# A change to a kernel

A Trainium2 kernel in raw Bass. Each change is traced through the code before it is run; then its result is given, and at the end why.

## The inputs

From the reference program:

~~~python
D_MODEL = 2048
BATCH = 1
SEQ = 512
DEPTH = 1
ATT_HEADS = 16
ATT_KV_HEADS = 2
HEAD_DIM = 64
ATT_WIDTH = ATT_HEADS * HEAD_DIM
KV_WIDTH = ATT_KV_HEADS * HEAD_DIM
WINDOW = 128
ATT_BLOCK = 128
ROT_DIM = HEAD_DIM // 4
ROPE_THETA = 500000.0
SSD_HEADS = 16
SSD_HEAD_DIM = 64
SSD_WIDTH = SSD_HEADS * SSD_HEAD_DIM
SSD_GROUPS = 2
SSD_STATE = 128
CONV_WIDTH = 4
SSD_CHUNK = 128
XBC_WIDTH = SSD_WIDTH + 2 * SSD_GROUPS * SSD_STATE
MIX_WIDTH = ATT_WIDTH + SSD_WIDTH
OFF_Q = ATT_WIDTH
OFF_K = OFF_Q + KV_WIDTH
OFF_V = OFF_K + KV_WIDTH
OFF_Z = OFF_V + SSD_WIDTH
OFF_XBC = OFF_Z + XBC_WIDTH
IN_WIDTH = OFF_XBC + SSD_HEADS
N_KEYS = 128
N_EXPERTS = N_KEYS * N_KEYS
PEER_HEADS = 8
PEER_KEY_DIM = 128
PEER_TOPK = 16
PEER_BLOCK = 128
ALPHA = (2.0 * DEPTH) ** 0.25
BETA = (8.0 * DEPTH) ** -0.25
LN_EPS = 1e-5
N_MOD = 6
kernel_name = "hymba_swa_ssd_peer_deepnorm_adaln"
_drawn_inputs = setup_inputs
def setup_inputs(seed: int = 0) -> dict:
    key = jax.random.key(seed)
    ks = jax.random.split(key, 24)
    f32 = jnp.float32
    nrm = lambda k, shape, s: jax.random.normal(k, shape, f32) * s
    half = PEER_KEY_DIM // 2
    dt0 = jnp.exp(jax.random.uniform(ks[7], (DEPTH, SSD_HEADS), f32, math.log(1e-3), math.log(1e-1)))
    dt_bias = dt0 + jnp.log(-jnp.expm1(-dt0))
    return {
        "x": nrm(ks[0], (BATCH, SEQ, D_MODEL), 1.0),
        "c": nrm(ks[1], (BATCH, D_MODEL), 1.0),
        "positions": jnp.broadcast_to(jnp.arange(SEQ, dtype=jnp.int32), (BATCH, SEQ)),
        "w_ada": nrm(ks[2], (DEPTH, D_MODEL, N_MOD * D_MODEL), 0.1 * D_MODEL ** -0.5),
        "b_ada": nrm(ks[3], (DEPTH, N_MOD * D_MODEL), 0.01),
        "w_in": nrm(ks[4], (DEPTH, D_MODEL, IN_WIDTH), D_MODEL ** -0.5),
        "conv_w": nrm(ks[5], (DEPTH, CONV_WIDTH, XBC_WIDTH), CONV_WIDTH ** -0.5),
        "conv_b": nrm(ks[6], (DEPTH, XBC_WIDTH), 0.01),
        "dt_bias": dt_bias,
        "a_log": jnp.log(jax.random.uniform(ks[8], (DEPTH, SSD_HEADS), f32, 1.0, 16.0)),
        "d_skip": 1.0 + nrm(ks[9], (DEPTH, SSD_HEADS), 0.01),
        "ssd_norm_w": 1.0 + nrm(ks[10], (DEPTH, SSD_WIDTH), 0.01),
        "attn_sinks": nrm(ks[11], (DEPTH, ATT_HEADS), 0.5),
        "w_out": nrm(ks[12], (DEPTH, MIX_WIDTH, D_MODEL), BETA * MIX_WIDTH ** -0.5),
        "ln1_g": 1.0 + nrm(ks[13], (DEPTH, D_MODEL), 0.01),
        "ln1_b": nrm(ks[14], (DEPTH, D_MODEL), 0.01),
        "peer_wq": nrm(ks[15], (DEPTH, D_MODEL, PEER_HEADS, PEER_KEY_DIM), D_MODEL ** -0.5),
        "peer_k1": nrm(ks[16], (DEPTH, N_KEYS, half), half ** -0.5),
        "peer_k2": nrm(ks[17], (DEPTH, N_KEYS, half), half ** -0.5),
        "peer_u": nrm(ks[18], (DEPTH, N_EXPERTS, D_MODEL), D_MODEL ** -0.5),
        "peer_v": nrm(ks[19], (DEPTH, N_EXPERTS, D_MODEL), BETA),
        "ln2_g": 1.0 + nrm(ks[20], (DEPTH, D_MODEL), 0.01),
        "ln2_b": nrm(ks[21], (DEPTH, D_MODEL), 0.01),
    }
def setup_inputs(seed=0):
    import zlib
    import numpy as np
    out = dict(_drawn_inputs(seed))
    spreads = {}
    factors = {'conv_b': 2.738,
     'd_skip': 4.076,
     'ssd_norm_w': 3.553,
     'attn_sinks': 7.692,
     'ln2_g': 5.741,
     'ln2_b': 5.526}
    for name, (base, spread) in spreads.items():
        noise = np.random.default_rng([zlib.crc32(name.encode()), seed]).standard_normal(out[name].shape)
        drawn = base * np.exp(spread * noise) if base else spread * noise
        out[name] = __import__('jax').numpy.asarray(drawn.astype(out[name].dtype))
    for name, factor in factors.items():
        out[name] = (out[name] * factor).astype(out[name].dtype)
    return out
~~~

## The kernel

This version passes the check below. Parts that the changes do not touch are left out, as marked.

~~~python
import math
from contextlib import ExitStack
import concourse.bass as bass
from concourse import mybir
P = 128
D = 2048
KT = D // P
S = 512
TB = S // P
HEADS, HD = 16, 64
KV = 2
GH = HEADS // KV
# ... lines 13 to 21 left out
PH, PK = 8, 16
NKEY = 128
PICKS = PH * PK
ALPHA = 2.0 ** 0.25
EPS = 1e-5
NEG = -1.0e30
DB = TB - 1
DT = DB * P
GT = 4
# ... lines 31 to 40 stand in the diff
F32R = mybir.dt.float32r
I32 = mybir.dt.int32
U32 = mybir.dt.uint32
ALU = mybir.AluOpType
ACT = mybir.ActivationFunctionType
AX = mybir.AxisListType.X
K = 1024
HT = 0
WIN = 8 * K
# ... lines 50 to 52 left out
WT = 22 * K
# ... lines 54 to 59 left out
RAW = GM + 2 * GT * DT
GEL = RAW + RAWS * UNIT
OUT4 = GEL + 2 * DT
RING = OUT4 + TB * D
SPREAD = 14 * K
STAGE = QZ
PARTS = 26 * K
WP, UP, HP = 2 * 2 * GT * DT, 2 * 2 * UNIT, 2 * KT * DT
LATE = PARTS + WP + UP + HP
# ... lines 69 to 73 left out
assert YLOW + KT * S <= LATE
assert RING + 2 * D <= 20 * K and LATE >= PARTS
class Steps:
    def __init__(self, engine, semaphore, base=0, held=None):
        self.engine, self.semaphore, self.base, self.held, self.n = engine, semaphore, base, held, 0
    def __call__(self, instruction):
        self.n += 1
        instruction.then_inc(self.semaphore, 1)
        self.engine.wait_ge(self.semaphore, self.base + self.n)
        if self.held is not None:
            self.engine.sem_inc(self.held, 1)
def over(ap, axis, n):
    wide = ap.unsqueeze(axis)
    shape = list(wide.shape)
    shape[axis] = n
    return wide.to_broadcast(shape)
class Group:
    def __init__(self, kind, c, p=None):
# ... lines 92 to 98 stand in the diff
        return at if self.p is None else self.p * (2 * times) + at
    def unit(self, j):
# ... lines 101 to 106 stand in the diff
    def tiles_at(self, j):
        if self.kind == "start":
            return [(i, due) for i in range(GT) for due in ("made", "high", "low")]
# ... lines 110 to 116 stand in the diff
        return due
    def steps(self):
        return range(max(len(self.units), 1))
def stream(engine, group):
    group(Group("start", 0))
    group(Group("ahead", 1))
# ... lines 123 to 129 stand in the diff
def decoder_layer(nc, x_rows, x_cols, c_cols, pos_cols, w_ada, b_ada_cols, w_slices, conv_w, conv_b,
                  dt_bias, a_log, d_skip, norm_w, sinks, w_out, ln1_g, ln1_b, w_q, keys, u_units, u_tab, v_tab,
                  ln2_g, ln2_b, out):
    with ExitStack() as ctx:
        def sb(name, shape, dt=F32):
            return ctx.enter_context(nc.sbuf_tensor(name, shape, dt))
        def sem(name):
            return ctx.enter_context(nc.semaphore(name))
        taken = {}
        def at(off, *dims, base=None):
            n = math.prod(dims)
            flat = (arena if base is None else base)[:, off:off + n]
            if len(dims) == 1:
                return flat
            names = "abcd"[:len(dims)]
            return flat.rearrange(f"p ({' '.join(names)}) -> p {' '.join(names)}", **dict(zip(names[1:], dims[1:])))
        def place(region, off, *dims):
            start = taken.get(region, off)
            taken[region] = start + math.prod(dims)
            return at(start, *dims)
# ... lines 150 to 154 left out
        iota = sb("iota", [P, NKEY])
# ... lines 156 to 177 left out
        with ExitStack() as first:
            def early(name, shape, dt=F32):
                return first.enter_context(nc.sbuf_tensor(name, shape, dt))
# ... lines 181 to 191 left out
        with nc.sbuf_tensor("arena", [P, ARENA], F32) as arena:
# ... lines 193 to 201 left out
        ps = ctx.enter_context(nc.psum_tensor("ps", [P, 8, 512], F32))
# ... lines 203 to 233 left out
        assert taken["b"] <= XCONV
# ... lines 235 to 247 left out
        assert taken["c"] <= QZ
        y_t = at(HT, KT, S, base=below_parts)
        wt = at(WT, 4, 1024, base=below_parts)
        g1b, sc2b, sh2b = (at(WIN + i * D, D) for i in range(3))
        h2 = at(WIN + 3 * D, TB, D)
        tmp2 = at(SPARE, D)
        x1 = at(QZ, TB, D)
        ln1gb, ln1bb = (at(LN1 + i * D, D) for i in range(2))
        late = LATE
        ids = place("d", late, TB, PICKS).bitcast(U32)
        gates = place("d", late, TB, PICKS)
# ... lines 259 to 266 stand in the diff
        sc = at(HT, 2, PH, NKEY)
        cand = at(HT + 4 * K, PH, PK, PK)
        hits = at(HT + 6 * K, PH, PK, PK)
        q8 = at(WIN, PH, S)
        top_v = place("e", WIN + 4 * K, 2, PH, PK)
        top_i = place("e", WIN + 4 * K, 2, PH, PK).bitcast(U32)
        top_f = place("e", WIN + 4 * K, 2, PH, PK)
        rest = at(HT + 6 * K, 2, PH, NKEY)
        pair_v = place("e", WIN + 4 * K, PH, PK)
        pair_i = place("e", WIN + 4 * K, PH, PK).bitcast(U32)
        part_u = place("e", WIN + 4 * K, 2, PH, PK).bitcast(U32)
        part_f = place("e", WIN + 4 * K, 2, PH, PK)
# ... lines 279 to 285 stand in the diff
        pre_gel = at(SPREAD + 4 * OH * NKEY + 3 * DT, 2, DT)
        assert SPREAD + 4 * OH * NKEY + 5 * DT <= 20 * K and STAGE + 2 * NKEY * TG <= PARTS + WP
        pre_raw = wt
        raw = at(RAW, RAWS, UNIT, base=below_parts)
        gel = at(GEL, 2, DT, base=below_parts)
        h2_t_dense = h2_t[:, :, 0:DT]
        out4 = at(OUT4, TB, D)
        acc_v = out4[:, DB, :]
        h2_now = h2[:, DB, :]
        ring = [at(o, D) for o in (RING, RING + D, WT, WT + D)]
        assert RING + 2 * D <= WIN + 3 * D + DB * D
        g2b = at(GM, D)
        x1_back = at(PARTS + WP + UP, TB, D)
        ln2gb, ln2bb = (at(PARTS + WP + UP + (TB + i) * D, D) for i in range(2))
# ... lines 300 to 337 left out
        (dt_in, dt_log, a_exp, block_in, qt_ps, kb_ps, cb_ps, xs_ps, q_ready, xs_ready, kv_ready, lg_done, lg_read, mx_ready,
# ... lines 339 to 344 left out
         y_ready, out_done, z_done, held, idx_held, var_ready, root_ready) = map(sem, names.split())
        wt_full = [sem(f"wt_full{i}") for i in range(4)]
        ring_full = [sem(f"ring_full{i}") for i in range(SLOTS)]
# ... lines 348 to 355 left out
        def _(sp):
# ... lines 357 to 361 left out
            def ada_tiles(m):
                for k in range(KT):
                    if not (isinstance(m, int) and k < 4):
                        sp.wait_ge(ada_used, m * KT + k - 3)
                    sp.dma_start(ada[:, k % 4, :], w_ada[k * P:(k + 1) * P, bass.ts(m, D)]).then_inc(ada_full[k % 4], 16)
# ... lines 367 to 370 left out
            def weights(slot, what):
                sp.dma_start(wt[:, slot, :], what).then_inc(wt_full[slot], 16)
# ... lines 373 to 381 left out
            with sp.Fori(1, 8) as i:
                for slot in range(4):
                    sp.wait_ge(wout_split, i * 4 + (slot - 3))
                    weights(slot, w_out[bass.ds(i * 4 + slot, 1), :, :].rearrange("a p n -> (a p) n"))
            for slot in range(4):
                sp.wait_ge(wout_split, 29 + slot)
                weights(slot, w_q[slot, :, :])
            with sp.Fori(1, 4) as i:
                for slot in range(4):
                    sp.wait_ge(wt_used, i * 4 + (slot - 3))
# ... lines 392 to 394 left out
            def store_gates(m):
                for n in range((m - 1) * P // TG, m * P // TG):
                    sp.wait_ge(g_staged, 2 + (n + 1) * TG // 4)
                    sp.dma_start(gates_out[:, n, :, :], stage[:, n % 2, :, :]).then_inc(g_stored[n % 2], 16)
            sp.wait_ge(q_ps, PH)
            sp.sem_inc(pre_split, RAWS)
# ... lines 401 to 414 left out
            for i in range(2):
                sp.wait_ge(g_stored[i], 16 * (1 + DT // TG // 2))
                sp.wait_ge(acts_stored[i], 16 * (1 + AHEAD * GT // 2))
            sp.wait_ge(x1_stored, 16)
            def read_back(g, i):
                if not (g.kind == "start" and i < 2):
                    sp.wait_ge(w_ready, g.val(GT, i - 1))
                sp.dma_start(gel[:, i % 2, :], acts_out[bass.ds(g.val(GT, i), 1), :, :].rearrange("a p n -> (a p) n"))\
                    .then_inc(gel_full[i % 2], 16)
            def group(g):
                if g.kind != "last":
                    if not (g.kind == "start" or g.second):
                        sp.wait_ge(w_made, g.val(GT, -GT))
                    buf = g.c % 2
                    sp.dma_start(gm[:, buf, :, :], gates_out[:, :, bass.ds(g.val(GT), GT), :].rearrange("p a b c -> p a (b c)"))\
                        .then_inc(gm_full[buf], 16)
                if g.kind == "start":
                    for i in range(GT):
                        read_back(g, i)
                for j, (table, i, half) in enumerate(g.units):
                    if g.kind == "ahead" and j % 2 == 0:
                        read_back(g, j // 2)
                    slot = j % RAWS
                    if g.second and j < RAWS:
                        continue
                    sp.wait_ge(unit_split, g.unit(j - RAWS + 1))
                    if table == "u":
                        what = u_units[bass.ds(g.val(2 * GT, 2 * i + half), 1), :, :]
                    else:
                        what = v_tiles[bass.ds(g.val(GT, i - GT), 1), :, half * UNIT:(half + 1) * UNIT]
                    sp.dma_start(raw[:, slot, :], what.rearrange("a p n -> (a p) n")).then_inc(raw_full[slot], 16)
            stream(sp, group)
            sp.wait_ge(unit_used, Group("last", GROUPS).unit(0))
# ... lines 448 to 455 left out
        def _(pool):
            for slot in range(2):
                pool.dma_start(win_raw[slot], w_slices[slot, :, :, :]).then_inc(win_full[slot], 16)
# ... lines 459 to 478 left out
            def win_low(i, more):
                for slot in range(2):
                    for j in range(2):
                        pool.wait_ge(win_high, i * 4 + (2 * slot + j + 1))
                        nc.gpsimd.tensor_tensor(win_parts[:, j, 1, :], win_raw[slot][:, j, :], win_parts[:, j, 0, :].bitcast(F32), ALU.subtract)\
                            .then_inc(win_split, 1)
                    if more:
                        pool.wait_ge(win_split, i * 4 + (2 * slot + 2))
                        pool.sem_inc(win_held, 1)
                        pool.dma_start(win_raw[slot], w_slices[bass.ds(i * 2 + (slot + 2), 1), :, :, :].rearrange("a p k n -> (a p) k n"))\
                            .then_inc(win_full[slot], 16)
            with pool.Fori(0, KT // 4) as i:
# ... lines 491 to 493 left out
            with pool.Fori(KT // 4, SLICES * KT // 4 - 1) as i:
                win_low(i, True)
            win_low(SLICES * KT // 4 - 1, False)
            with pool.Fori(0, 2 * KT // 4) as i:
# ... lines 498 to 501 left out
            for m in range(TB):
                with pool.Fori(0, WIN_PAIRS) as i:
                    for j in range(4):
                        pool.wait_ge(pre_high, i * 4 + (m * WIN_UNITS + j + 1))
# ... lines 506 to 536 stand in the diff
                pool.wait_ge(y_normed, m + 1)
                nc.gpsimd.tensor_tensor(row, row, ln2gb, ALU.mult).then_inc(y_gained, 1)
                pool.wait_ge(y_gained, m + 1)
                nc.gpsimd.tensor_tensor(row, row, ln2bb, ALU.add).then_inc(y_ready, 1)
        @block.scalar
        def _(act):
            own = Steps(act, act_own)
            act.wait_ge(c_loaded, 16)
            nc.scalar.activation(c_act[:, :], c_tmp[:, :], ACT.Exp, scale=-1.0).then_inc(c_exp, 1)
# ... lines 546 to 548 left out
            act.sem_inc(proj_bank_free, 4)
# ... lines 550 to 554 left out
            def slice_parts(s, copied):
                win_high_part(s, 0)
                for m in range(4):
                    act.wait_ge(proj_done, s * 4 + (m - 3))
                    cols, to = copied(m)
                    nc.scalar.activation(to, ps[:, m, 0:cols], ACT.Copy).then_inc(proj_bank_free, 1)
# ... lines 561 to 594 left out
            def roots(n):
# ... lines 596 to 598 left out
                nc.scalar.activation(root[:, :], root[:, :], ACT.Exp, scale=-0.5).then_inc(root_ready, 1)
            def exps(b, u):
                act.wait_ge(mx_ready, b * 4 + (u + 1))
                nc.scalar.activation(es[:, u % 2, :], es[:, u % 2, :], ACT.Exp)
                for i in range(4):
                    row = lg[:, u % 2, i // 2, i % 2, :]
# ... lines 605 to 609 left out
            with act.Fori(0, TB) as b:
# ... lines 611 to 630 left out
                nc.scalar.activation(y_t[:, 0:8, bass.ts(b, P)], wide(0, 8, P), ACT.Copy).then_inc(yt_act, 1)
# ... lines 632 to 642 left out
            for i, row in enumerate((g1b, sc2b, sh2b)):
                act.wait_ge(row_ps, i + 1)
                nc.scalar.activation(row, wide(4 * (i % 2), D), ACT.Copy).then_inc(row_ready, 1)
            act.wait_ge(y_split, 2)
            act.sem_inc(wout_used, 2)
# ... lines 648 to 664 left out
            act.sem_inc(g_stored[0], 16)
            act.sem_inc(g_stored[1], 16)
            act.wait_ge(x1_stored, 16)
            def scores(m):
                act.wait_ge(sc_ps, m + 1)
                if m:
                    act.wait_ge(sc_used, m)
                nc.scalar.activation(sc, wide(0, 2, PH, NKEY), ACT.Copy).then_inc(sc_ready, 1)
            def gates_by_expert(m):
                with act.Fori(0, P // (2 * TG)) as i:
# ... lines 675 to 681 stand in the diff
                def gelu(i, b):
                    tiles = i * 2 + (m * 2 * WIN_PAIRS + b + 1)
                    act.wait_ge(pre_used, i * 4 + (m * WIN_UNITS + 2 * b + 2 + 2))
                    act.wait_ge(acts_stored[b], i * 16 + 16 * (m * WIN_PAIRS + 1))
                    nc.scalar.activation(pre_gel[:, b, :], ps[:, 6 + b, 0:DT], ACT.Gelu).then_inc(pre_gelu, 1)
                    act.wait_ge(pre_gelu, tiles + 2)
                    act.dma_start(acts_out[bass.ds(tiles - 1, 1), :, :].rearrange("a p n -> (a p) n"), pre_gel[:, b, :])\
                        .then_inc(acts_stored[b], 16)
                def pair(i, first):
                    for j in range(4):
# ... lines 692 to 694 left out
                        if j == 1 and not first:
# ... lines 696 to 699 left out
                with act.Fori(1, WIN_PAIRS) as i:
                    pair(i, False)
                gelu(WIN_PAIRS - 1, 1)
            act.sem_inc(pre_used, 2)
            for i in range(2):
                act.sem_inc(acts_stored[i], 16)
            scores(0)
            for m in range(TB):
                ahead(m)
                act.wait_ge(pair_sub, m + 1)
                nc.scalar.activation(pair_v, pair_v, ACT.Exp).then_inc(pair_exp, 1)
                if m + 1 < TB:
                    scores(m + 1)
                    act.wait_ge(cols_ps, m + 1)
                    nc.scalar.activation(pick_cols[:, :, m * P:(m + 1) * P], ps[:, 6, 0:3 * P].rearrange("p (a b) -> p a b", a=3), ACT.Copy)\
# ... lines 715 to 717 left out
            def group(g):
                buf = g.c % 2
                for j in g.steps():
                    if g.units:
                        act.wait_ge(raw_full[j % RAWS], g.unit(0) * 4 + (16 * (j // RAWS + 1)))
# ... lines 723 to 729 stand in the diff
                        if due == "gelu":
                            act.wait_ge(unit_used, g.unit(g.units.index(("u", i, 1)) + 1))
                            act.wait_ge(w_ready, g.val(GT, i - 1))
                            nc.scalar.activation(gel[:, i % 2, :], ps[:, 6 + i % 2, 0:DT], ACT.Gelu).then_inc(tile_gelu, 1)
                        if due == "high":
                            act.wait_ge(w_made, g.val(GT, i + 1))
                            nc.scalar.activation(w_parts[:, buf, 0, i, :], gel[:, i % 2, :], ACT.Copy).then_inc(w_high, 1)
            stream(act, group)
# ... lines 738 to 740 left out
            with act.Fori(0, TB) as m:
                roots(m + 2 * TB)
        @block.vector
        def _(dve):
            own = Steps(dve, dve_own)
            dve.wait_ge(c_exp, 1)
            own(nc.vector.tensor_scalar(c_act[:, :], c_act[:, :], 1.0, None, ALU.add))
# ... lines 748 to 789 left out
            for k in range(KT + 1):
                if k < KT:
                    nc.vector.tensor_scalar(h_cols[:, k, :], h_cols[:, k, :], mod_cols[:, KT + k:KT + k + 1], mod_cols[:, k:k + 1],
                                            ALU.mult, ALU.add).then_inc(h_ready, 1)
# ... lines 794 to 832 left out
            def logits(b, u, step):
                i = u % 2
                dve.wait_ge(lg_done, b * 4 + (u + 1))
                rows = lg[:, i, :, :, :].rearrange("p a b k -> p (a b) k")
# ... lines 837 to 874 left out
            with dve.Fori(0, TB) as b:
# ... lines 876 to 891 left out
                nc.vector.tensor_copy(kdup, over(qk[:, HEADS:, :], 2, 2)).then_inc(block_in, 1)
# ... lines 893 to 913 left out
                nc.vector.tensor_tensor(xw, xdt, over(dte, 2, HD), ALU.mult).then_inc(xw_ready, 1)
# ... lines 915 to 925 left out
                nc.vector.tensor_tensor(state, tmp, wide(2, HEADS, HD), ALU.add).then_inc(state_new, 1)
# ... lines 927 to 935 left out
                nc.vector.tensor_scalar(var[:, :], ss, 1.0 / (GH * HD), EPS, ALU.mult, ALU.add).then_inc(var_ready, 1)
# ... lines 937 to 942 left out
                nc.vector.tensor_tensor(y_t[:, 8:16, bass.ts(b, P)], wide(2, 8, P), over(normw[:, :], 2, P), ALU.mult).then_inc(yt_dve, 1)
# ... lines 944 to 949 left out
            dve.sem_inc(mix_read, 4)
# ... lines 951 to 959 left out
            def normalise(n, row, step):
# ... lines 961 to 964 left out
                nc.vector.tensor_scalar(var[:, 0:1], mv[:, 1:2], EPS, None, ALU.add).then_inc(var_ready, 1)
# ... lines 966 to 969 left out
            with dve.Fori(0, TB) as m:
                step = Steps(dve, dve_own, m * 10 + start1, held)
                row = x1[:, bass.ds(m, 1), :].rearrange("p a b -> p (a b)")
                h_row = h2[:, bass.ds(m, 1), :].rearrange("p a b -> p (a b)")
                step(normalise(m + TB, row, step))
                step(nc.vector.tensor_tensor(row, row, ln1gb, ALU.mult))
                step(nc.vector.tensor_tensor(row, row, ln1bb, ALU.add))
                step(nc.vector.tensor_tensor(h_row, row, sc2b, ALU.mult))
                nc.vector.tensor_tensor(h_row, h_row, sh2b, ALU.add).then_inc(h2_ready, 1)
                assert step.n == 10, step.n
            own.n += TB * 10
            def best16(rows, step):
                for values, _, source, _ in rows:
                    ins = nc.vector.max(values[:, 0:8], source)
                step(ins)
                for values, indices, source, scratch in rows:
# ... lines 986 to 988 left out
                for values, _, _, scratch in rows:
                    ins = nc.vector.max(values[:, 8:16], scratch)
                step(ins)
                for values, indices, _, scratch in rows:
                    ins = nc.vector.max_index(indices[:, 8:16], values[:, 8:16], scratch)
                step(ins)
            dve.wait_ge(h2_high, 1)
            nc.vector.tensor_tensor(h2_parts[:, 1, :, :], h2_t_dense, h2_parts[:, 0, :, :].bitcast(F32), ALU.subtract)\
                .then_inc(h2_split, 1)
# ... lines 998 to 1004 stand in the diff
                dve.sem_inc(held, 1)
                best16([(top_v[:, side, h, :], top_i[:, side, h, :], sc[:, side, h, :], rest[:, side, h, :])
                        for side in range(2) for h in range(PH)], step)
                step(nc.vector.tensor_copy(top_f, top_i))
                step(nc.vector.tensor_tensor(cand, over(top_v[:, 0, :, :], 3, PK), over(top_v[:, 1, :, :], 2, PK), ALU.add))
# ... lines 1010 to 1012 left out
                nc.vector.tensor_tensor(pair_v, pair_v, over(pick_sum, 2, PK), ALU.subtract).then_inc(pair_sub, 1)
# ... lines 1014 to 1017 left out
                dve.sem_inc(held, 1)
                for side in range(2):
                    flat = hits.rearrange("p a b c -> p (a b) c")
                    places = part_f[:, side, :, :].rearrange("p a b -> p (a b)")
                    step(nc.vector.tensor_tensor(flat, over(iota[:, 0:PK], 1, PICKS), over(places, 2, PK), ALU.is_equal))
                    step(nc.vector.tensor_tensor(hits, hits, over(top_f[:, side, :, :], 2, PK), ALU.mult))
                    step(nc.vector.tensor_reduce(part_id[:, side, :, :].rearrange("p a b -> p (a b)"), flat, AX, ALU.add))
                step(nc.vector.scalar_tensor_tensor(part_f[:, 0, :, :], part_id[:, 0, :, :], float(NKEY), part_id[:, 1, :, :],
                                                    ALU.mult, ALU.add))
                nc.vector.tensor_copy(ids[:, bass.ds(m, 1), :].rearrange("p a (b c) -> p (a b) c", c=PK), part_f[:, 0, :, :])
                dve.wait_ge(pair_exp, m + 1)
                step(nc.vector.tensor_reduce(pick_sum, pair_v, AX, ALU.add))
                step(nc.vector.reciprocal(pick_sum, pick_sum))
                nc.vector.tensor_tensor(gates[:, bass.ds(m, 1), :].rearrange("p a (b c) -> p (a b) c", c=PK), pair_v,
                                        over(pick_sum, 2, PK), ALU.mult).then_inc(topk_done, 1)
                dve.wait_ge(topk_done, m + 1)
                dve.sem_inc(sc_used, 1)
# ... lines 1035 to 1047 stand in the diff
                select(m)
# ... lines 1049 to 1082 stand in the diff
                        dve.wait_ge(high_done, g.unit(j + 1))
                        nc.vector.tensor_tensor(split[:, j % 2, 1, :], raw[:, j % RAWS, :], split[:, j % 2, 0, :].bitcast(F32), ALU.subtract)\
# ... lines 1085 to 1091 stand in the diff
                            dve.wait_ge(gm_full[buf], g.round(16, 16))
                            act_t = gel[:, i % 2, :].rearrange("p (a b) -> p a b", b=TG)
                            nc.vector.tensor_tensor(act_t, act_t, gm[:, buf, :, i * TG:(i + 1) * TG], ALU.mult).then_inc(w_made, 1)
                        if due == "low":
# ... lines 1096 to 1102 stand in the diff
                            add_values(g, 0, j - 9, g.unit(8))
                    elif g.kind != "start":
                        for m in range(DB):
                            if j == 0 and not g.second:
                                add_values(g, 1, m, g.unit(0))
                            if j == 4:
                                add_values(g, 0, m, g.unit(4))
# ... lines 1110 to 1126 stand in the diff
            start3 = own.n
            with dve.Fori(0, TB) as m:
                step = Steps(dve, dve_own, m * 8 + start3, held)
                row = out4[:, bass.ds(m, 1), :].rearrange("p a b -> p (a b)")
                step(nc.vector.tensor_tensor(row, row, g2b, ALU.mult))
                step(nc.vector.scalar_tensor_tensor(row, x1_back[:, bass.ds(m, 1), :].rearrange("p a b -> p (a b)"), ALPHA, row,
                                                    ALU.mult, ALU.add))
                normalise(m + 2 * TB, row, step).then_inc(y_normed, 1)
                dve.wait_ge(y_normed, m + 1)
                dve.sem_inc(held, 1)
                assert step.n == 8, step.n
        @block.tensor
        def _(pe):
            def mod_sums(m):
                pe.wait_ge(ada_used, (m + 1) * KT)
                for k in range(KT):
                    ins = nc.tensor.matmul(ps[:, 4, k:k + 1], acc[:, k * P:(k + 1) * P], ones[:, 0:1], start=True, stop=True)
# ... lines 1144 to 1179 left out
            def logits(b, u):
                if u:
                    pe.wait_ge(lg_read, b * 4 + u)
                for pair in range(2):
                    for par in range(2):
                        rows = slice(64 * par, 64 * par + 64)
# ... lines 1186 to 1293 left out
            with pe.Fori(0, 2) as n:
# ... lines 1295 to 1308 left out
                pe.sem_inc(wout_used, 1)
# ... lines 1310 to 1327 left out
            def scores(m):
                if m:
                    pe.wait_ge(sc_ready, m)
                for h in range(PH):
                    for side in range(2):
                        rows = slice(64 * side, 64 * side + 64)
                        ins = nc.tensor.matmul(wide(0, 2, PH, NKEY)[:, side, h, :], q8[rows, h, m * P:(m + 1) * P],
                                               key_t[rows, :], start=True, stop=True)
                ins.then_inc(sc_ps, 1)
            def ahead(m):
                with pe.Fori(0, WIN_PAIRS) as n:
# ... lines 1339 to 1344 left out
            def unit(j, b, half):
                high, low = split[:, j % 2, 0, :], split[:, j % 2, 1, :]
                for kk in range(8):
                    k = half * 8 + kk
                    cols = slice(kk * P, (kk + 1) * P)
                    for n, (lhs, rhs) in enumerate(((high, 0), (high, 1), (low, 0))):
                        ins = nc.tensor.matmul(ps[:, 6 + b, 0:DT], lhs[:, cols], h2_parts[:, rhs, k, :],
                                               start=k == 0 and n == 0, stop=k == KT - 1 and n == 2)
                return ins
            def turned(m):
                pe.wait_ge(topk_done, m + 1)
                pe.wait_ge(pre_gelu, (m + 1) * 2 * WIN_PAIRS + 2)
                for i, what in enumerate((part_id[:, 0, :, :], part_id[:, 1, :, :], gates[:, m, :].rearrange("p (a b) -> p a b", b=PK))):
                    ins = turn(ps[:, 6, i * P:(i + 1) * P], what.rearrange("p a b -> p (a b)"))
                ins.then_inc(cols_ps, 1)
# ... lines 1360 to 1372 stand in the diff
            pe.sem_inc(pre_gelu, 2)
            scores(0)
            scores(1)
            pe.wait_ge(h2_split, 1)
            for m in range(TB):
                if m:
                    pe.wait_ge(cols_ready, m)
                ahead(m)
                if m < DB:
# ... lines 1382 to 1391 left out
            def group(g):
                buf = (g.c - 1) % 2
                if g.kind == "last":
                    pe.wait_ge(tile_gelu, (GROUPS - AHEAD) * GT + 2)
                    second_gate(0)
                for j, (table, i, half) in enumerate(g.units):
                    pe.wait_ge(unit_split, g.unit(j + 1))
                    if table == "u":
                        if half == 0:
                            pe.wait_ge(tile_gelu, g.val(GT, i + 1 - AHEAD * GT))
                        ins = unit(j, i % 2, half)
                    else:
                        high, low = split[:, j % 2, 0, :], split[:, j % 2, 1, :]
                        pe.wait_ge(w_ready, g.val(GT, i + 1 - GT))
                        for m in range(DB):
                            if i == 0 and not (g.second and half == 0):
                                pe.wait_ge(v_read, g.val(2 * DB, (half - 2) * DB + m - DB + 1))
                            for n, (lhs, rhs) in enumerate(((0, high), (0, low), (1, high))):
                                for b in range(2):
                                    ins = nc.tensor.matmul(ps[:, 2 * m + b, :], w_parts[:, buf, lhs, i, m * P:(m + 1) * P], rhs[:, b * 512:(b + 1) * 512],
                                                           start=i == 0 and n == 0, stop=i == GT - 1 and n == 2)
                    ins.then_inc(unit_used, 1)
            pe.wait_ge(pre_gelu, AHEAD * GT + 2)
            pe.wait_ge(cols_ready, DB)
            pe.wait_ge(g_staged, DT // 4 + 2)
            pe.sem_inc(tile_gelu, 2)
# ... lines 1418 to 1470 left out
~~~

## The check

Each version is built for the chip and then run in the instruction-level simulator with its race detector on. The run must end, and the outputs must be finite and agree with the reference within bounds. A version can fail by a data race, a semaphore race, a deadlock, NaN or inf, wrong values, a read of memory that it has not written, or a refusal by the build. The simulator fills memory that was never written with NaN and refuses most reads of bytes that still belong to an earlier tile.

## Change 1, to the kernel above

~~~diff
--- before.py
+++ after.py
@@ -31,10 +31,13 @@
 GROUPS = NKEY // GT
 UNIT = 1024
 RAWS = 4
-SLOTS = PICKS // GROUPS
+SLOTS = 4
 TG = 16
 OH = 8
-AHEAD = 6
+HOTS = 4
+AHEAD = 8
+FEW, MANY = 1, 5
+assert FEW * AHEAD + MANY * (GROUPS - AHEAD) == PICKS
 WIN_PAIRS = AHEAD * GT // TB // 2
 WIN_UNITS = 4 * WIN_PAIRS
 F32 = mybir.dt.float32
@@ -92,7 +95,7 @@
         self.kind, self.c, self.p = kind, c, p
         u = [("u", i, half) for i in range(GT) for half in range(2)]
         v = [("v", i, half) for half in range(2) for i in range(GT)]
-        self.units = {"start": [], "ahead": v, "full": u[:4] + v[:4] + u[4:] + v[4:], "last": v}[kind]
+        self.units = {"start": [], "ahead": v, "first": u[:4] + v[:4] + u[4:] + v[4:], "full": u[:4] + v[:4] + u[4:] + v[4:], "last": v}[kind]
         self.second = p is None and c == 1
     def val(self, times, plus=0):
         at = times * self.c + plus
@@ -101,6 +104,26 @@
         if self.kind == "ahead":
             return self.val(2 * GT, j - 2 * GT)
         return self.val(4 * GT, j - 2 * GT * (AHEAD + 1))
+    def picks(self):
+        return MANY if self.kind in ("first", "full", "last") else FEW
+    def sums(self):
+        return {"start": 0, "ahead": FEW, "first": FEW, "full": MANY, "last": MANY}[self.kind]
+    def pick(self, q):
+        if self.kind in ("start", "ahead"):
+            return self.val(FEW, q)
+        return self.val(MANY, q + (FEW - MANY) * AHEAD)
+    def row(self, q):
+        if self.kind in ("start", "ahead"):
+            return self.val(2 * FEW, q)
+        return self.val(2 * MANY, q + 2 * (FEW - MANY) * AHEAD)
+    def slot(self, q):
+        n = 2 * FEW * min(self.c, AHEAD) if self.kind in ("start", "ahead") else 2 * MANY * self.c + 2 * (FEW - MANY) * AHEAD
+        return (n + q) % SLOTS
+    def ring(self, q):
+        at = self.slot(q)
+        if self.kind in ("start", "ahead"):
+            return self.val(8 * FEW, 4 * q - 4 * at + 16)
+        return self.val(8 * MANY, 4 * q + 8 * (FEW - MANY) * AHEAD - 4 * at + 16)
     def round(self, times, plus=0):
         at = times * (self.c // 2) + plus
         return at if self.p is None else self.p * times + at
@@ -110,7 +133,7 @@
         if self.kind == "ahead":
             return [(j // 2, "made")] if j % 2 == 0 else [(j // 2, "high"), (j // 2, "low")]
         due = []
-        if self.kind == "full":
+        if self.kind in ("first", "full"):
             for i in range(GT):
                 since = j - self.units.index(("u", i, 1))
                 due += [(i, what) for what in {2: ("gelu", "made"), 3: ("high",), 4: ("low",)}.get(since, ())]
@@ -123,7 +146,9 @@
     with engine.Fori(1, AHEAD // 2) as p:
         for c in range(2):
             group(Group("ahead", c, p))
-    with engine.Fori(AHEAD // 2, GROUPS // 2) as p:
+    group(Group("first", AHEAD))
+    group(Group("full", AHEAD + 1))
+    with engine.Fori(AHEAD // 2 + 1, GROUPS // 2) as p:
         for c in range(2):
             group(Group("full", c, p))
     group(Group("last", GROUPS))
@@ -259,8 +284,8 @@
         key_t = place("d", late, NKEY)
         stats = place("d", late, 4, 6)
         mv = place("d", late, 2)
-        act4 = place("d", late, SLOTS)
-        w4 = place("d", late, SLOTS)
+        act4 = place("d", late, MANY)
+        w4 = place("d", late, MANY)
         idx = place("d", late, SLOTS).bitcast(U32)
         assert taken["d"] <= ARENA
         h2_t = at(HT, KT, S, base=below_parts)
@@ -279,7 +304,7 @@
         part_id = place("e", WIN + 4 * K, 2, PH, PK)
         pick_sum = place("e", WIN + 4 * K, PH)
         assert taken["e"] <= WIN + 6 * K
-        one_hot = at(SPREAD, 2, 2, OH, NKEY)
+        one_hot = [at(o, 2, OH, NKEY) for o in (SPREAD, SPREAD + 2 * OH * NKEY, WIN, WIN + 2 * OH * NKEY)]
         pick_cols = at(SPREAD + 4 * OH * NKEY, 3, DT)
         stage = at(STAGE, 2, NKEY, TG)
         gm = at(GM, 2, DT // TG, GT * TG, base=below_parts)
@@ -506,31 +531,38 @@
                         nc.gpsimd.tensor_tensor(split[:, j % 2, 1, :], pre_raw[:, j, :], split[:, j % 2, 0, :].bitcast(F32), ALU.subtract)\
                             .then_inc(pre_split, 1)
                 if m:
-                    with pool.Fori((m - 1) * P // (2 * OH), m * P // (2 * OH)) as i:
-                        for buf in range(2):
-                            pool.wait_ge(hot_ready, i * 2 + (buf + 1))
+                    with pool.Fori((m - 1) * P // (HOTS * OH), m * P // (HOTS * OH)) as i:
+                        for buf in range(HOTS):
+                            pool.wait_ge(hot_ready, i * HOTS + (buf + 1))
                             pool.sem_inc(spread, 1)
-                            rows = one_hot[:, buf, 1, :, :]
-                            nc.gpsimd.tensor_tensor(rows, rows, over(pick_cols[:, 2, bass.ds(i * (2 * OH) + buf * OH, OH)], 2, NKEY), ALU.mult)\
+                            rows = one_hot[buf][:, 1, :, :]
+                            nc.gpsimd.tensor_tensor(rows, rows, over(pick_cols[:, 2, bass.ds(i * (HOTS * OH) + buf * OH, OH)], 2, NKEY), ALU.mult)\
                                 .then_inc(hot_gated, 1)
             pool.wait_ge(topk_done, TB)
-            pool.wait_ge(g_ps, DT // 4 + 2 * OH // 4)
+            pool.wait_ge(g_ps, DT // 4 + HOTS * OH // 4)
             pool.wait_ge(pre_split, AHEAD * GT * 2 + RAWS)
             for i in range(2):
                 pool.wait_ge(acts_stored[i], 16 * (1 + AHEAD * GT // 2))
-            with pool.Fori(0, GROUPS) as i:
-                for t, table in enumerate((u_tab, v_tab)):
-                    for slot in range(SLOTS):
-                        count = i * (2 * SLOTS) + (t * SLOTS + slot + 1)
-                        pool.wait_ge(row_used, count)
-                        pool.sem_inc(idx_held, 1)
-                        nc.gpsimd.tensor_copy(idx[:, slot:slot + 1], ids[:, DB, bass.ds(i * SLOTS + slot, 1)]).then_inc(idx_copied, 1)
-                        pool.wait_ge(idx_copied, count)
-                        pool.sem_inc(idx_held, 1)
-                        nc.gpsimd.indirect_dma_start(
-                            out=ring[slot], out_offset=None, in_=table[:, :],
-                            in_offset=bass.IndirectOffsetOnAxis(ap=idx[:, slot:slot + 1], axis=0),
-                        ).then_inc(ring_full[slot], 16)
+            def gathered(table, row, pick, slot):
+                pool.wait_ge(row_used, row + 1)
+                pool.sem_inc(idx_held, 1)
+                nc.gpsimd.tensor_copy(idx[:, slot:slot + 1], ids[:, DB, bass.ds(pick, 1)]).then_inc(idx_copied, 1)
+                pool.wait_ge(idx_copied, row + 1)
+                pool.sem_inc(idx_held, 1)
+                nc.gpsimd.indirect_dma_start(
+                    out=ring[slot], out_offset=None, in_=table[:, :],
+                    in_offset=bass.IndirectOffsetOnAxis(ap=idx[:, slot:slot + 1], axis=0),
+                ).then_inc(ring_full[slot], 16)
+            def picked(sets, rows, picks, n):
+                for c in range(sets):
+                    for t, table in enumerate((u_tab, v_tab)):
+                        for q in range(n):
+                            at_row = 2 * n * c + t * n + q
+                            gathered(table, rows + at_row, picks + (n * c + q), at_row % SLOTS)
+            with pool.Fori(0, AHEAD // 2) as i:
+                picked(2, i * (4 * FEW), i * (2 * FEW), FEW)
+            with pool.Fori(0, (GROUPS - AHEAD) // 2) as i:
+                picked(2, i * (4 * MANY) + 2 * FEW * AHEAD, i * (2 * MANY) + FEW * AHEAD, MANY)
             pool.wait_ge(tail_loaded, 3 * 16)
             for m in range(TB):
                 row = out4[:, m, :]
@@ -675,7 +707,7 @@
                     for st in range(2):
                         act.wait_ge(g_stored[st], i * 16 + 16 * (m * (P // TG // 2) + 1))
                         for q in range(TG // 4):
-                            act.wait_ge(g_ps, i * (2 * TG // 4) + (m * P + st * TG) // 4 + (2 * OH // 4 + q + 1))
+                            act.wait_ge(g_ps, i * (2 * TG // 4) + ((m * P + st * TG) // 4 + (HOTS * OH // 4 + q + 1)))
                             nc.scalar.activation(stage[:, st, :, 4 * q:4 * q + 4], wide(4 + q % 2, 4, NKEY).rearrange("p t i -> p i t"), ACT.Copy)\
                                 .then_inc(g_staged, 1)
             def ahead(m):
@@ -723,7 +755,7 @@
                         if not (g.second and j < 2):
                             act.wait_ge(unit_used, g.unit(j - 1))
                         nc.scalar.activation(split[:, j % 2, 0, :], raw[:, j % RAWS, :], ACT.Copy).then_inc(high_done, 1)
-                    if j == 1:
+                    if j == 0 and g.kind != "start":
                         act.wait_ge(dots_done, g.val(1))
                         nc.scalar.activation(act4, act4, ACT.Gelu).then_inc(gelu_done, 1)
                     for i, due in g.tiles_at(j):
@@ -998,7 +1030,7 @@
             dve.sem_inc(parts_read, 1)
             start2 = own.n
             TOP_STEPS = 22
-            dve.sem_inc(g_ps, 2 * OH // 4)
+            dve.sem_inc(g_ps, HOTS * OH // 4)
             def select(m):
                 step = Steps(dve, dve_own, m * TOP_STEPS + start2, held)
                 dve.wait_ge(sc_ready, m + 1)
@@ -1035,13 +1067,14 @@
                 assert step.n == TOP_STEPS, step.n
             def one_hots(m):
                 dve.wait_ge(cols_ready, m + 1)
+                dve.wait_ge(sc_ps, TB)
                 dve.sem_inc(held, 1)
-                with dve.Fori(0, P // (2 * OH)) as i:
-                    for buf in range(2):
-                        dve.wait_ge(g_ps, m * (P // 4) + i * (2 * OH // 4) + (buf * OH // 4 + OH // 4))
+                with dve.Fori(0, P // (HOTS * OH)) as i:
+                    for buf in range(HOTS):
+                        dve.wait_ge(g_ps, m * (P // 4) + i * (HOTS * OH // 4) + (buf * OH // 4 + OH // 4))
                         dve.sem_inc(held, 1)
-                        now = bass.ds(m * P + i * (2 * OH) + buf * OH, OH)
-                        nc.vector.tensor_tensor(one_hot[:, buf, :, :, :], over(over(iota[:, :], 1, OH), 1, 2),
+                        now = bass.ds(m * P + i * (HOTS * OH) + buf * OH, OH)
+                        nc.vector.tensor_tensor(one_hot[buf], over(over(iota[:, :], 1, OH), 1, 2),
                                                 over(pick_cols[:, 0:2, now], 3, NKEY), ALU.is_equal).then_inc(hot_ready, 1)
             select(0)
             with dve.Fori(1, TB) as m:
@@ -1049,34 +1082,38 @@
                 one_hots(m - 1)
             own.n += TB * TOP_STEPS
             dve.sem_inc(row_used, SLOTS)
-            dve.wait_ge(g_ps, DT // 4 + 2 * OH // 4)
+            dve.wait_ge(g_ps, DT // 4 + HOTS * OH // 4)
             own(nc.vector.memset(out4, 0.0))
             def add_values(g, half, m, units_used):
                 dve.wait_ge(unit_used, units_used)
                 row = out4[:, m, half * UNIT:(half + 1) * UNIT]
                 nc.vector.tensor_tensor(row, row, wide(2 * m, UNIT), ALU.add).then_inc(v_read, 1)
             def dot(g, q):
-                dve.wait_ge(ring_full[q], g.val(32, 16))
-                nc.vector.tensor_tensor_reduce(out=ring[q], in0=ring[q], in1=h2_now, scale=1.0, scalar=0.0,
+                slot = g.slot(q)
+                dve.wait_ge(ring_full[slot], g.ring(q))
+                nc.vector.tensor_tensor_reduce(out=ring[slot], in0=ring[slot], in1=h2_now, scale=1.0, scalar=0.0,
                                                op0=ALU.mult, op1=ALU.add, accum_out=act4[:, q:q + 1]).then_inc(row_used, 1)
-                if q == SLOTS - 1:
-                    dve.wait_ge(row_used, g.val(2 * SLOTS, 2 * SLOTS))
+                if q == g.picks() - 1:
+                    dve.wait_ge(row_used, g.row(q + 1 + SLOTS))
                     dve.sem_inc(dots_done, 1)
             def weigh(g):
+                n = g.sums()
                 dve.wait_ge(gelu_done, g.val(1))
-                dve.wait_ge(row_used, g.val(2 * SLOTS, 0))
-                nc.vector.tensor_tensor(w4, act4, gates[:, DB, bass.ds(g.val(SLOTS, -SLOTS), SLOTS)], ALU.mult).then_inc(picks_w, 1)
+                dve.wait_ge(row_used, g.row(SLOTS - n))
+                nc.vector.tensor_tensor(w4[:, 0:n], act4[:, 0:n], gates[:, DB, bass.ds(g.pick(-n), n)], ALU.mult).then_inc(picks_w, 1)
                 dve.wait_ge(picks_w, g.val(1))
             def add_row(g, q):
-                dve.wait_ge(ring_full[q], g.val(32))
-                dve.wait_ge(row_used, g.val(2 * SLOTS, q))
-                nc.vector.scalar_tensor_tensor(acc_v, ring[q], w4[:, q:q + 1], acc_v, ALU.mult, ALU.add).then_inc(row_used, 1)
-            PICK_STEPS = {"start": ((), ()), "ahead": ((1, 2, 3, 5), (5, 6, 7, 7)),
-                          "full": ((4, 5, 6, 7), (8, 12, 14, 15)), "last": ((1, 2, 3, 5), ())}
+                n = g.sums()
+                slot = g.slot(q - n)
+                dve.wait_ge(ring_full[slot], g.ring(q - n))
+                dve.wait_ge(row_used, g.row(q - n + SLOTS))
+                nc.vector.scalar_tensor_tensor(acc_v, ring[slot], w4[:, q:q + 1], acc_v, ALU.mult, ALU.add).then_inc(row_used, 1)
+            PICK_STEPS = {"start": ((), ()), "ahead": ((3,), (6,)), "first": ((4,), (7, 8, 12, 13, 14)),
+                          "full": ((0, 4, 5, 6, 7), (8, 12, 13, 14, 15)), "last": ((1, 2, 3, 5, 6), ())}
             def group(g):
                 buf = g.c % 2
                 if g.kind == "start":
-                    for q in range(SLOTS):
+                    for q in range(g.picks()):
                         dot(g, q)
                 for j in g.steps():
                     if g.units:
@@ -1085,7 +1122,7 @@
                             .then_inc(unit_split, 1)
                     for i, due in g.tiles_at(j):
                         if due == "made":
-                            if g.kind == "full":
+                            if g.kind in ("first", "full"):
                                 dve.wait_ge(tile_gelu, g.val(GT, i + 1 + 2 - AHEAD * GT))
                             else:
                                 dve.wait_ge(gel_full[i % 2], g.val(16 * GT // 2, 16 * (i // 2 + 1)))
@@ -1096,7 +1133,7 @@
                             dve.wait_ge(w_high, g.val(GT, i + 1))
                             nc.vector.tensor_tensor(w_parts[:, buf, 1, i, :], gel[:, i % 2, :], w_parts[:, buf, 0, i, :].bitcast(F32), ALU.subtract)\
                                 .then_inc(w_ready, 1)
-                    if g.kind == "full":
+                    if g.kind in ("first", "full"):
                         if j in (1, 2, 3):
                             add_values(g, 1, j - 1, g.unit(0))
                         if j in (9, 10, 11):
@@ -1110,17 +1147,17 @@
                     sums, dots = PICK_STEPS[g.kind]
                     if sums and j == min(2, sums[0]):
                         weigh(g)
-                    for q in range(SLOTS):
-                        if sums and sums[q] == j:
+                    for q, step_at in enumerate(sums):
+                        if step_at == j:
                             add_row(g, q)
-                    for q in range(SLOTS):
-                        if dots and dots[q] == j:
+                    for q, step_at in enumerate(dots):
+                        if step_at == j:
                             dot(g, q)
                 if g.kind == "last":
                     for m in range(DB):
                         add_values(g, 1, m, g.unit(8))
             stream(dve, group)
-            dve.wait_ge(row_used, (2 * GROUPS + 1) * SLOTS)
+            dve.wait_ge(row_used, 2 * PICKS + SLOTS)
             dve.wait_ge(v_read, 2 * GROUPS * DB)
             dve.wait_ge(tail_loaded, 3 * 16)
             dve.wait_ge(tail_row_ready, 2)
@@ -1360,13 +1397,13 @@
                 pe.wait_ge(cols_ps, m + 1)
                 pe.sem_inc(parts_read, 1)
             def gates_by_expert(m):
-                with pe.Fori(0, P // (2 * OH)) as i:
-                    for buf in range(2):
-                        pe.wait_ge(hot_gated, i * 2 + (m * (P // OH) + buf + 1))
+                with pe.Fori(0, P // (HOTS * OH)) as i:
+                    for buf in range(HOTS):
+                        pe.wait_ge(hot_gated, i * HOTS + (m * (P // OH) + buf + 1))
                         for quad in range(OH // 4):
-                            pe.wait_ge(g_staged, i * (2 * OH // 4) + ((m * P + buf * OH) // 4 + quad + 1))
+                            pe.wait_ge(g_staged, i * (HOTS * OH // 4) + ((m * P + buf * OH) // 4 + quad + 1))
                             for t in range(4 * quad, 4 * quad + 4):
-                                ins = nc.tensor.matmul(ps[:, 4 + quad, (t % 4) * P:(t % 4 + 1) * P], one_hot[:, buf, 0, t, :], one_hot[:, buf, 1, t, :],
+                                ins = nc.tensor.matmul(ps[:, 4 + quad, (t % 4) * P:(t % 4 + 1) * P], one_hot[buf][:, 0, t, :], one_hot[buf][:, 1, t, :],
                                                        start=True, stop=True)
                             ins.then_inc(g_ps, 1)
             pe.sem_inc(g_staged, 2)
~~~

### Trace

1. The diff, in order.
 - Constants: `SLOTS = 4`, `HOTS = 4`, `AHEAD` 6 to 8, `FEW, MANY = 1, 5`.
 - `Group`: a kind "first" and the helpers `picks`, `sums`, `pick`, `row`, `slot`, `ring`.
 - `stream`: groups 8 and 9 peeled out of the loop.
 - `act4`, `w4`: width `MANY`.
 - `one_hot`: four buffers, two of them at `WIN`.
 - Pool: hot loop by `HOTS`; gathers rewritten on `row_used`, `idx_copied`, `ring_full`.
 - Scalar: `g_ps` offset; Gelu of `act4` moved to j = 0.
 - Vector: `g_ps` credit, a wait on `sc_ps`, new row accounting and `PICK_STEPS`.
 - PE: `gates_by_expert` by `HOTS`.

2. Constants. `GROUPS` is 32, so the old `SLOTS` was 128 // 32 = 4, the same number. 1*8 + 5*24 = 128 meets the new assert. `WIN_PAIRS` becomes 4 and `WIN_UNITS` 16. Region "d" grows by two words: 49152 + 512 + 512 + 128 + 24 + 2 puts `act4` at 50330, and `idx` ends at 50344. `ARENA` is left out; the growth is 8 bytes.

3. Stream. Groups run start 0, ahead 1, p = 1..3 giving 2..7, first 8, full 9, p = 5..15 giving 10..31, last 32. Units before group 8 number 7*8 = 56; `g.unit(0)` gives 16*8 - 8*9 = 56. Group 9 gives 72, which is 56 + 16. `round(16, 16)` at c = 8 is 80, the fifth load of buffer 0.

4. Are row numbers right across the switch from one pick to five? The pool issues set c as u rows, then v rows. For c = 7 the rows are 14 and 15; set 8 starts at 2*FEW*AHEAD = 16. On the vector side `row(0)` at c = 8 is 80 - 64 = 16. The "first" group adds `slot(-1)` = 15 % 4 = 3 with `pick(-1)` = 40 - 1 - 32 = 7, while the pool put v row 15 of pick 7 into slot 3. At c = 32, `row(-5)` = 251, and five sums end at 256 rows. The final `2 * PICKS + SLOTS` = 260 includes the credit of 4. The numbers agree.

5. Ring counts. Row r is fill r // 4 of slot r % 4, needing 16*(r // 4) + 16. Row 15: `ring(-1)` at c = 8 is 320 - 4 - 256 - 12 + 16 = 64, as needed. Row 20 (q = 4, slot 0): 320 + 16 - 256 - 0 + 16 = 96 = 16*6, correct. For p loops, four ahead rows or 20 full rows pass per trip, both multiples of 4, so static slots hold.

6. May a gather overwrite a live slot? `pool.wait_ge(row_used, row + 1)` with credit 4 means row r - 4 is consumed. Consumption order is v of c - 1, then u of c: full uses sums (0,4,5,6,7), dots (8,12,13,14,15), monotone and matching issue order. The same wait proves the old DMA landed, since the vector waited for the full 16; `idx[:, slot]` is therefore free too. Each slot has its own semaphore, meeting the Trainium skill's DMA warning about two in-flight DMAs sharing one.

7. Can five rows over four slots stall? Row 20 needs row 16 consumed: dot 0 at j = 7 of "first", dot 4 at j = 14. Both sides advance in row order, so no cycle forms.

8. `weigh` at j = 0 in a full group waits `gelu_done` >= c. Scalar at j = 0 first makes the high half, then waits `dots_done` >= c, posted at j = 15 of group c - 1 (or in "start"). The vector's j = 0 split needs only `high_done`, issued before the Gelu. No cycle.

9. Vector read-after-write. The skill's VectorE page says DRAIN does not order same-engine reads. `add_row` waits `row_used >= g.row(q - n + SLOTS)`: at c = 8, 19, meaning rows 0..14 done. `weigh` waits `row(SLOTS - n)`, also 19, and then `picks_w`. The accumulator chain on `acc_v` and the reuse of `w4` are covered.

10. Gelu reads all five columns of `act4`. In groups 1..8 only column 0 has been written by a dot, so who wrote columns 1..4? No printed line writes them under that name before the dots of group 8. `weigh` reads `act4[:, 0:n]` with n = 1, and the later dots overwrite columns 1..4, so nothing from them reaches the output. The words 50331..50334 lie in the arena tail above `LATE`. Whether an earlier layout wrote them is in omitted lines. This stays an open risk of E or G.

11. Four one-hot buffers. Sizes are 2*8*128 = 2048 words: 14K..18K as before, and 8K..12K. `q8` occupies 8K..12K exactly; `top_v` starts at 12K, `rest` ends at 8K. The `q8` readers are the `scores` matmuls, and `dve.wait_ge(sc_ps, TB)` waits for the last of them.

12. Does that wait deadlock? `sc_ps` = 4 needs `scores(3)`, which needs `sc_ready` 3, from Scalar's `scores(2)`, which needs `sc_used` 2, posted by `select(1)`. That precedes `one_hots(0)` on the vector. The PE must place `scores(3)` before `gates_by_expert(0)`; those lines are left out. With `scores(0)` and `scores(1)` issued ahead, `scores(3)` belongs to iteration 1, but its place relative to the gates is unseen.

13. Credits. Hot n = 4i + buf waits `g_ps` >= 32m + 2n + 2 with credit 8, so hot n - 4 has left the PE; four buffers match. Scalar waits real count + 8. PE waits `hot_gated` i*4 + m*16 + buf + 1; m = 0, i = 3, buf = 3 gives 16. `g_staged` keeps credit 2 for two banks, so banks 4 and 5 stay protected. Pool columns i*32 + buf*8 equal the vector's.

14. Later occupants. `memset(out4)` and the gathers wait `DT // 4 + 8`, all 96 quads. SP loads in `stream` wait both `g_stored`, downstream of those matmuls. The new `WIN` buffers are dead by then.

15. Weighing. All counts close at the seam 7/8, in the middle and at 32. Riskiest is the `WIN` reuse, closed by `dve.wait_ge(sc_ps, TB)`. Two residual risks rest on omitted lines: the contents of four unused `act4` columns, whose values the sums never take, and the PE's placement of `scores(3)`. The forecast is a pass, with moderate confidence.

Verdict before the run: it passes the check (chance of passing: 60 in 100).

### Result

The version read memory that it had not written, or went out of bounds.

~~~text
RuntimeError: Attempt to read data for sbuf tensor arena (id: 44) accessed memory that's partially uninitialized
~~~

## Trying a fix

Step 10 named the fault as its open risk. The first Gelu, in group 1, reads five columns of `act4` in `arena`, but the "start" dot wrote only column 0: hence "partially uninitialized". The Gelu must cover only the `g.sums()` columns that `weigh` reads.

~~~diff
--- before.py
+++ after.py
@@ -758,5 +758,5 @@
                     if j == 0 and g.kind != "start":
                         act.wait_ge(dots_done, g.val(1))
-                        nc.scalar.activation(act4, act4, ACT.Gelu).then_inc(gelu_done, 1)
+                        nc.scalar.activation(act4[:, 0:g.sums()], act4[:, 0:g.sums()], ACT.Gelu).then_inc(gelu_done, 1)
                     for i, due in g.tiles_at(j):
                         if due == "gelu":
~~~

Groups 1 to 8 apply the Gelu to one column, groups 9 to 32 to five, and the dots of the group before wrote exactly those columns, with `dots_done` between. `weigh` reads the same width. No count or space changes. The remaining risk is a race or wrong value at the seam in groups 8 and 9, which the stopped run could hide; the row and ring counts there agree, so a pass is likely. Chance of passing: 83 in 100.

The patched version passed the check.

The pass confirms that the width of the Gelu operands was the fault and that the row, slot and ring counts at the seam also hold in the simulator; the patched version was not run on a chip. The patch cures the fault by removing the read of unwritten columns. It adds no wait and gives up no part of the change. A `memset` of `act4` before "start", ordered before its dots, would be another place to mend; it was not run.

## Why change 1 failed

The deciding rule is the stated check: it refuses a read of unwritten memory such as this Gelu's, whatever becomes of the value. Before the change, "start" ran `for q in range(SLOTS):`, so its dots filled the whole of the old `act4` before any Gelu, and the operands `act4, act4` were safe.

By the code a chip would give the same sums (not run): `weigh` takes `act4[:, 0:n]` with n = 1 until group 8.

The trace in hindsight. Step 10 held the fault and let it go. It argued that "nothing from them reaches the output" and left the rest open. Step 15 repeated that argument and forecast a pass. Step 10 also says that no printed line writes columns 1..4 before the dots of group 8. The printed Gelu of group 1 has the whole of `act4` as its output, so it would write them, but only from the unwritten values that it reads.

The assumption was that an unused result makes the read acceptable, or that earlier tenants of words 50331 to 50334 had filled them. The new `range(g.picks())` stood in the diff beside an unchanged `act4, act4` operand. Those printed lines made the failure the better forecast.

Step 8 has a smaller error: `dots_done` is posted at j = 15 only by a "full" group. By `PICK_STEPS` an "ahead" group posts it at j = 6 and "first" at j = 14. The absence of a cycle there still holds, as the pass of the patched version agrees.

To carry over. When a change makes the number of filled columns of a buffer vary by phase, compare every whole-buffer read with the columns already written when it first runs; under this check an unwritten column can fail even if its result is never used.
